# A change to a kernel

A Trainium2 kernel in raw Bass. Each change is traced through the code before it is run; then its result is given, and at the end why.

## The inputs

From the reference program:

~~~python
D_MODEL = 1024
BATCH = 1
SEQ = 2048
DEPTH = 2
DEC_BATCH = 8
DEC_SEQ = 4
PAST_LEN = 2048
PAGE_SIZE = 128
MIX_WIDTH = D_MODEL
RWKV_WIDTH = MIX_WIDTH // 2
RWKV_HEAD_DIM = 64
RWKV_HEADS = RWKV_WIDTH // RWKV_HEAD_DIM
DECAY_RANK = 64
ICLR_RANK = 64
DIFF_WIDTH = MIX_WIDTH - RWKV_WIDTH
DIFF_HEAD_DIM = 64
DIFF_K_DIM = 2 * DIFF_HEAD_DIM
DIFF_V_DIM = 2 * DIFF_HEAD_DIM
DIFF_HEADS = DIFF_WIDTH // DIFF_V_DIM
DIFF_QK = DIFF_HEADS * DIFF_K_DIM
SHIFT_COLS = 3 * RWKV_WIDTH + DECAY_RANK + ICLR_RANK
IN_COLS = SHIFT_COLS + RWKV_WIDTH + 2 * DIFF_QK + DIFF_WIDTH + DIFF_WIDTH
Q_BLOCK = 128
RMS_EPS = 1e-6
SUBLN_EPS = 1e-5
GN_EPS = 64e-5
kernel_name = "hymba_rwkv7_diffattn_step"
~~~

The reference program's inputs, by name, type and shape:

~~~text
x_prompt: float32 [1, 2048, 1024]
x_sample: float32 [8, 4, 1024]
cache_k: float32 [2, 160, 128, 4, 128]
cache_v: float32 [2, 160, 128, 4, 128]
page_table: int32 [8, 16]
state_rwkv: float32 [2, 8, 8, 64, 64]
state_shift: float32 [2, 8, 1664]
norm_w: float32 [2, 1024]
w_in: float32 [2, 1024, 4224]
shift_mu: float32 [2, 1664]
decay_w0: float32 [2, 512]
decay_lora_b: float32 [2, 64, 512]
iclr_a0: float32 [2, 512]
iclr_lora_b: float32 [2, 64, 512]
key_k: float32 [2, 512]
key_a: float32 [2, 512]
bonus_r_k: float32 [2, 8, 64]
lnx_w: float32 [2, 512]
lnx_b: float32 [2, 512]
lam_q1: float32 [2, 64]
lam_k1: float32 [2, 64]
lam_q2: float32 [2, 64]
lam_k2: float32 [2, 64]
subln_w: float32 [2, 128]
w_out: float32 [2, 1024, 1024]
final_norm_w: float32 [1024]
~~~

## The kernel

This version passes the check below. Parts that the changes do not touch are left out, as marked.

~~~python
import math
from contextlib import ExitStack
import concourse.bass as bass
from concourse import mybir
from concourse.alu_op_type import AluOpType as ALU
ACT = mybir.ActivationFunctionType
AX = mybir.AxisListType
F32 = mybir.dt.float32
F32R = mybir.dt.float32r
I32 = mybir.dt.int32
P = 128
ARENA = 49000
D = 1024
KT = D // P
SEQ = 2048
NS = 32
TOK = SEQ + NS
DEPTH = 2
COLS = 4224
CB = COLS // P
NT = SEQ // P
GRP = 512
# ... lines 23 to 26 left out
CH = 64
NC = GRP // CH
C_LINKS = 2 * 16 + 2 * 16 + 5
LEVELS = (2, 4, 8, 16, 32)
DECAY = math.exp(-0.5)
HEADS = 4
SUBLN_EPS = 1e-5
ORDER = [t for i in range(NT // 2) for t in (i, NT - 1 - i)]
BLOCKS = [i // 4 + 1 for i in ORDER]
FIRST = [sum(BLOCKS[:i]) for i in range(NT + 1)]
# ... lines 37 to 40 left out
class Mark:
    def __init__(self, sem, per, unit=1, credit=0):
        self.sem, self.per, self.unit, self.credit, self.j = sem, per, unit, credit, 0
    def inc(self, ins):
        ins.then_inc(self.sem, self.unit)
        self.j += 1
    def link(self, eng, n, ins):
        self.inc(ins)
        self.wait(eng, n, self.j)
    def wait(self, eng, n, j):
        assert 0 < j <= self.per
        eng.wait_ge(self.sem, (n * self.per + j + self.credit) * self.unit)
        if eng is Mark.pe and not isinstance(n, int):
            eng.sem_inc(Mark.tick, 1)
# ... lines 55 to 57 left out
    def wait_ge(self, eng, n, j):
        if isinstance(n, int) and n == 0:
            return
        eng.wait_ge(self.sem, ((n - 1) * self.per + j) * self.unit)
# ... lines 62 to 84 left out
def build(nc, ins, outs):
# ... lines 86 to 89 left out
    with ctx:
# ... lines 91 to 96 left out
        psum = ps("psum", [P, 8, 512])
# ... lines 98 to 105 left out
        bank = [psum[:, i, :] for i in range(8)]
        ident = sb("ident", [P, P])
# ... lines 108 to 129 left out
        xt, ht = cv(2, D), cv(2, D)
        sqj, st = cv(D), cv(8)
# ... lines 132 to 136 left out
        a_xs = [sem("a_x0"), sem("a_x1")]
        a_ssq, a_var, a_rstd, a_h, a_tr, a_ev, a_nw = [sem("a_" + n) for n in ("ssq", "var", "rstd", "h", "tr", "ev", "nw")]
# ... lines 139 to 146 left out
        B_bd, K_bd, R_bd = cv(NC, P), cv(NC, P), cv(2, NC, P)
        SMB, SMK = cv(NC, 2, P), cv(NC, 2, P)
        A_tok, Bh_tok, Kh_tok = cv(NC, P), cv(NC, P), cv(NC, P)
        bd_zero = arena[:, bd0:cv.at]
        prm, dpr, lwp = cv(4, 16), cv(4, 8), cv(4, 2, P)
        raw, rawl, gate, lin = cv(3, GRP + 1), cv(GRP + 1), cv(GRP), cv(GRP)
        cop, xk, xr = cv(4, GRP), cv(GRP), cv(GRP)
        ld, ta, L = cv(GRP), cv(GRP), cv(GRP)
        E, Ei = cv(2, NC, CH + 1), cv(GRP)
        kkr, kks, rn, kkn, kf, bb, rkb = [cv(GRP) for _ in range(7)]
        bv, sg = cv(2, GRP), cv(2, GRP)
        RAV, BKh, kst = cv(NC, 3, CH), cv(NC, 2, CH), cv(2, GRP)
        X, XT, Yl = cv(NC, P), cv(NC, P), cv(NC, P)
        V_tok, MV, Uv, U, WT = cv(NC, CH), cv(NC, CH), cv(NC, CH), cv(NC, CH), cv(NC, P)
        Z = cv(4, 2, CH)
        yc, ysq, ysb, mix = cv(GRP), cv(GRP), cv(GRP), cv(GRP)
        fst = cv(4, NC)
        mS, mR, mX1, mL, ones_b = cv(P), cv(GRP), cv(P), cv(len(LEVELS), P), cv(P)
        r_sems = []
        def mark(name, per, unit=1, credit=0):
            m = Mark(psem("r_" + name), per, unit, credit)
            r_sems.append(m.sem)
            return m
        NL = len(LEVELS)
# ... lines 171 to 181 stand in the diff
        x0t, xx, xt_ok = mark("xt_first", 4), mark("x_added", 2 * NL), mark("xt_copied", 2 * NL)
        avE, bkE = mark("av_out", 1), mark("bk_out", 1)
        yP, yD, xP, tP = mark("y_made", 2 * NL), mark("y_masked", 2 * NL), mark("x_made", 2 * NL), mark("x_turned", 2 * NL)
        mvP, mvA, wtP, wtA, uvP, uvA = [mark(n, 1) for n in ("mv_made", "mv_out", "wt_made", "wt_out", "uv_made", "uv_out")]
        uP, uD, zP, zD, yAll = mark("u_made", NC), mark("u_summed", NC), mark("z_made", NC), mark("z_new", NC), mark("y_all", 1)
        F_SUM, F_NEG, F_YC, F_VAR, F_REC, F_YN, F_Y2, F_MIX = range(1, 9)
        fD, fA, fP = mark("post_vector", 8), mark("post_scalar", 4), mark("post_tensor", 1)
        FA_SQ, FA_RT, FA_C0, FA_C1 = range(1, 5)
        hs = lambda h: slice(64 * h, 64 * h + 64)
        c8 = lambda v: v.rearrange("p (c t) -> p c t", c=NC)
        c4b = lambda g: bank[g].rearrange("p (c t) -> p c t", c=4)
        gq = lambda g: slice(4 * g, 4 * g + 4)
# ... lines 194 to 200 left out
        def dyn(start, n):
            return slice(start, start + n) if isinstance(start, int) else bass.ds(start, n)
        def rwkv_sync(sp, l):
            for dst, src in ((mS, "mS"), (mR, "mR"), (mX1, "mX1"), (mL, "mL"), (ones_b, "ones_b")):
                sp.dma_start(dst, ins[src]).then_inc(r_cst, 16)
            sp.dma_start(prm[:, :, :], ins["prm"][bass.ds(l * 4, 4)].rearrange("c p k -> p c k")).then_inc(r_cst, 16)
            sp.dma_start(lwp[:, :, :, :], ins["lorap"][bass.ds(l, 1)].rearrange("l p c a k -> (l p) c a k")).then_inc(r_cst, 16)
            def pair(s_, p_):
                if p_ is None:
                    return
                n, cb, tg = p_
                if cb == 0:
                    free_lora.wait_before(sp, tg)
                    sp.dma_start(rawl[:, :], PT[bass.ds(l * COLS + 12 * P, P), dyn(tg * GRP, GRP + 1)]).then_inc(r_inl, 16)
                free_raw.wait_before(sp, n)
                for j in (1, 0, 2):
                    sp.dma_start(raw[:, j, :], PT[bass.ds(l * COLS + (j * RW + cb * P), P), dyn(tg * GRP, GRP + 1)]).then_inc(r_in, 16)
                pD.wait_ge(sp, n, sD_SG)
# ... lines 219 to 225 stand in the diff
                    act.wait_ge(r_inl, (tg + 1) * 16)
                    lA.inc(act.activation(cop[:, 3, :], rawl[:, 1:GRP + 1], ACT.Copy, scale=dpr[:, 0, 3:4]))
                act.wait_ge(r_in, (n + 1) * 48)
                for j in (1, 0, 2):
                    pA.inc(act.activation(cop[:, j, :], raw[:, j, 1:GRP + 1], ACT.Copy, scale=dpr[:, cb, j:j + 1]))
                if cb == 0:
                    lD.wait(act, tg, 1)
                    lA.inc(act.activation(lin[0:64, :], lin[0:64, :], ACT.Tanh))
                    lA.close()
# ... lines 235 to 248 stand in the diff
                if k == 0:
                    fD.wait(act, n, F_YC)
                    fA.inc(act.activation(ysq[:, :], yc[:, :], ACT.Square))
                elif k == 1:
                    fD.wait(act, n, F_VAR)
                    fA.inc(act.activation(fst[:, 2, :], fst[:, 1, :], ACT.Sqrt, bias=eps_gn[:, :], scale=1.0 / CH))
                elif k == 2:
                    fP.wait(act, n, 1)
                    for h in range(2):
                        fA.inc(act.activation(c8(ysb[hs(h), :]), psum[0:64, 6:8, :].rearrange("p b (c q) -> p (b c) q", c=4)[:, :, hs(h)], ACT.Copy))
                    fA.close()
                elif k == 3:
                    fD.wait(act, n, F_MIX)
                    act.dma_start(MT[cb * P:(cb + 1) * P, dyn(tg * GRP, GRP)], mix[:, :]).then_inc(r_out, 16)
            def pair(s_, p_):
                if p_:
                    prep(p_)
                    n = p_[0]
                    scK.wait(act, n, 1)
                    kcp.inc(act.activation(kst[:, 0, :], bank[2], ACT.Copy))
                    for g in range(2):
                        tP.wait(act, n, g + 1)
                        xt_ok.inc(act.activation(X[:, gq(g), :], c4b(g), ACT.Copy))
                    scK.wait(act, n, 2)
                    kcp.inc(act.activation(kst[:, 1, :], bank[3], ACT.Copy))
                    tAV.wait(act, n, 1)
                    tw4 = psum[:, 4:6, :].rearrange("p b (c q) -> p (b c) q", c=4)
                    act.activation(A_tok[0:64, :, 0:64], tw4[0:64, :, 0:64], ACT.Copy)
                    act.activation(A_tok[64:128, :, 64:128], tw4[0:64, :, 64:128], ACT.Copy)
                    act.activation(V_tok[0:64, :, :], tw4[64:128, :, 0:64], ACT.Copy)
                    avE.inc(act.activation(V_tok[64:128, :, :], tw4[64:128, :, 64:128], ACT.Copy))
# ... lines 280 to 282 left out
                if p_:
                    tBK.wait(act, n, 1)
                    tw6 = psum[:, 6:8, :].rearrange("p b (c q) -> p (b c) q", c=4)
                    act.activation(Bh_tok[0:64, :, 0:64], tw6[0:64, :, 0:64], ACT.Copy)
                    act.activation(Bh_tok[64:128, :, 64:128], tw6[0:64, :, 64:128], ACT.Copy)
                    act.activation(Kh_tok[0:64, :, 0:64], tw6[64:128, :, 0:64], ACT.Copy)
                    bkE.inc(act.activation(Kh_tok[64:128, :, 64:128], tw6[64:128, :, 64:128], ACT.Copy))
                    mvP.wait(act, n, 1)
                    mvA.inc(act.activation(MV[:, :, :], c8(bank[4]), ACT.Copy))
                    for v in range(NL - 1):
                        for g in range(2):
                            tP.wait(act, n, 2 * v + g + 3)
                            xt_ok.inc(act.activation(XT[:, gq(g), :], c4b(g), ACT.Copy))
# ... lines 296 to 298 left out
                    for g in range(2):
                        w_ = act.activation(WT[:, gq(g), :], c4b(g), ACT.Copy)
                    wtA.inc(w_)
                    uvP.wait(act, n, 1)
                    uvA.inc(act.activation(Uv[:, :, :], c8(bank[5]), ACT.Copy))
                    for m in (kcp, xt_ok, avE, bkE, mvA, wtA, uvA):
                        m.close()
                elif s_:
                    post(s_, 2)
                if s_:
                    post(s_, 3)
            units(act, pair)
            for c in range(4):
                act.dma_start(outs["sp"][bass.ds(l * RW + c * P, P), :], Z[:, c, 0, :]).then_inc(r_out, 16)
# ... lines 313 to 319 stand in the diff
                    return
                n, cb, tg = p_
                q = cb % 2
                smK.wait_ge(pool, n, 2)
                pD.wait(pool, n, sD_XK)
                pG.link(pool, n, pool.tensor_tensor(kkr[:, :], xk[:, :], prm[:, cb, 6:7].to_broadcast([P, GRP]), ALU.mult))
                pG.inc(pool.tensor_tensor(kks[:, :], kkr[:, :], kkr[:, :], ALU.mult))
                pA.wait(pool, n, sA_E)
                pG.link(pool, n, pool.tensor_tensor(RAV[:, :, 0, :], c8(xr[:, :]), E[:, q, :, 1:CH + 1], ALU.mult))
                for h in range(2):
                    r_ = pool.tensor_tensor(R_bd[hs(h), q, :, hs(h)], c8(xr[hs(h), :]), E[hs(h), q, :, 1:CH + 1], ALU.mult)
                pG.inc(r_)
                pA.wait(pool, n, sA_EI)
                pD.wait(pool, n, sD_KF2)
                for h in range(2):
                    pG.inc(pool.tensor_tensor(K_bd[hs(h), :, hs(h)], c8(kf[hs(h), :]), c8(Ei[hs(h), :]), ALU.mult))
                pG.wait(pool, n, sG_K1)
                pD.wait(pool, n, sD_B1)
                for h in range(2):
                    pe_ = E[hs(h), q, :, CH:CH + 1].to_broadcast([64, NC, CH])
                    pool.tensor_tensor(BKh[hs(h), :, 0, :], B_bd[hs(h), :, hs(h)], pe_, ALU.mult)
                    b_ = pool.tensor_tensor(BKh[hs(h), :, 1, :], K_bd[hs(h), :, hs(h)], pe_, ALU.mult)
                pG.link(pool, n, b_)
                pD.wait(pool, n, sD_BV)
                pG.link(pool, n, pool.tensor_tensor(bv[:, q, :], bv[:, q, :], prm[:, cb, 10:11].to_broadcast([P, GRP]), ALU.add))
                pG.close()
                for g in range(2):
                    kcp.wait(pool, n, g + 1)
                    for h in range(2):
                        k_ = pool.tensor_tensor(SMK[hs(h), gq(g), :, hs(h)], kst[hs(h), g, :].rearrange("p (c x t) -> p c x t", c=4, x=2),
                                                mS[hs(h), :].rearrange("p (x t) -> p x t", x=2).unsqueeze(1).to_broadcast([64, 4, 2, 64]), ALU.mult)
# ... lines 351 to 353 left out
        def rwkv_vector(dve, l):
            free_raw.grant(dve)
            free_lora.grant(dve)
            dve.sem_inc(r_out, 16)
            dve.wait_ge(r_cst, 16 * 7)
            dve.memset(Z[:, :, :, :], 0.0)
# ... lines 360 to 366 stand in the diff
                def mixed(out, j, mu, prev):
                    pA.wait(dve, n, j)
                    return dve.scalar_tensor_tensor(out, prev, prm[:, cb, mu:mu + 1], cop[:, mu, :], ALU.mult, ALU.add)
                if k == sD_XK:
                    if cb == 0:
                        lA.wait(dve, tg, 1)
                        lD.inc(dve.scalar_tensor_tensor(lin[:, :], rawl[:, 0:GRP], prm[:, 0, 3:4], cop[:, 3, :], ALU.mult, ALU.add))
                        lD.wait(dve, tg, 1)
                        dve.sem_inc(free_lora.sem, 1)
                        lD.close()
                    i_ = mixed(xk[:, :], sA_CK, 1, raw[:, 1, 0:GRP])
                elif k == sD_XR:
                    i_ = mixed(xr[:, :], sA_CR, 0, raw[:, 0, 0:GRP])
                elif k == sD_XV:
# ... lines 381 to 415 stand in the diff
                elif k == sD_BB:
                    i_ = dve.scalar_tensor_tensor(bb[:, :], ta[:, :], 1.0, kkn[:, :], ALU.add, ALU.mult)
                elif k in (sD_B0, sD_B1):
                    h = k - sD_B0
                    pD.wait(dve, n, sD_BB)
                    i_ = dve.scalar_tensor_tensor(B_bd[hs(h), :, hs(h)], c8(bb[hs(h), :]), 0.5, c8(Ei[hs(h), :]), ALU.mult, ALU.mult)
                elif k == sD_BV:
                    pP.wait(dve, n, sP_BO)
                    i_ = dve.tensor_tensor(c8(bv[:, q, :]), c8(bank[7]), RAV[:, :, 2, :], ALU.mult)
                pD.inc(i_)
            def chain(s_, c, half):
# ... lines 427 to 430 left out
                else:
                    zP.wait(dve, n, c + 1)
                    if c:
                        zD.wait(dve, n, c)
                    zD.inc(dve.scalar_tensor_tensor(Z[:, cb, (c + 1) % 2, :], Z[:, cb, c % 2, :], E[:, cb % 2, c, CH:CH + 1],
                                                    bank[1][:, c * CH:(c + 1) * CH], ALU.mult, ALU.add))
            def post(s_, k):
                n, cb, tg = s_
                bc = lambda v: v.unsqueeze(2).to_broadcast([P, NC, CH])
                if k == F_SUM:
                    yAll.wait(dve, n, 1)
                    i_ = dve.tensor_reduce(fst[:, 0, :], c8(bank[3]), AX.X, ALU.add)
                elif k == F_NEG:
                    fD.wait(dve, n, F_SUM)
                    i_ = dve.tensor_scalar(fst[:, 0, :], fst[:, 0, :], 1.0 / CH, None, ALU.mult)
                elif k == F_YC:
                    fD.wait(dve, n, F_NEG)
                    i_ = dve.tensor_tensor(c8(yc[:, :]), c8(bank[3]), bc(fst[:, 0, :]), ALU.subtract)
                elif k == F_VAR:
                    fA.wait(dve, n, FA_SQ)
                    i_ = dve.tensor_reduce(fst[:, 1, :], c8(ysq[:, :]), AX.X, ALU.add)
                elif k == F_REC:
                    fA.wait(dve, n, FA_RT)
                    i_ = dve.reciprocal(fst[:, 3, :], fst[:, 2, :])
                elif k == F_YN:
                    fD.wait(dve, n, F_REC)
                    i_ = dve.tensor_tensor(c8(yc[:, :]), c8(yc[:, :]), bc(fst[:, 3, :]), ALU.mult)
                elif k == F_Y2:
                    fA.wait(dve, n, FA_C1)
                    pG.wait(dve, n, sG_BV)
                    i_ = dve.scalar_tensor_tensor(ysb[:, :], ysb[:, :], prm[:, cb, 9:10], bv[:, cb % 2, :], ALU.mult, ALU.add)
                elif k == F_MIX:
                    fD.wait(dve, n, F_Y2)
                    dve.wait_ge(r_out, (n + 1) * 16)
                    i_ = dve.scalar_tensor_tensor(mix[:, :], sg[:, cb % 2, :], 0.5, ysb[:, :], ALU.mult, ALU.mult)
                fD.inc(i_)
            def pair(s_, p_):
                todo = list(range(1, sD_BV + 1)) if p_ else []
                for c in range(NC if s_ else 0):
                    for half in range(2):
                        chain(s_, c, half)
                        if todo:
                            prep(p_, todo.pop(0))
                for k in todo:
                    prep(p_, k)
# ... lines 476 to 478 left out
                if p_:
                    n = p_[0]
                    for g in range(2):
                        scB.wait(dve, n, g + 1)
                        for h in range(2):
                            i_ = dve.tensor_tensor(SMB[hs(h), gq(g), :, hs(h)], bank[g][hs(h)].rearrange("p (c x t) -> p c x t", c=4, x=2),
                                                   mS[hs(h), :].rearrange("p (x t) -> p x t", x=2).unsqueeze(1).to_broadcast([64, 4, 2, 64]), ALU.mult)
                        smB.inc(i_)
                    wide = lambda m: m.unsqueeze(1).to_broadcast([P, 4, P])
                    for g in range(2):
                        smB.wait(dve, n, g + 1)
                        x0t.link(dve, n, dve.tensor_tensor(XT[:, gq(g), :], SMB[:, gq(g), 1, :], wide(mX1[:, :]), ALU.mult))
                        x0t.inc(dve.tensor_tensor(XT[:, gq(g), :], XT[:, gq(g), :], wide(ident[:, :]), ALU.add))
                    for v in range(NL):
# ... lines 493 to 498 stand in the diff
                            xP.wait(dve, n, 2 * v + g + 1)
                            dst = X if v < NL - 1 else XT
                            if v < NL - 1:
                                xt_ok.wait(dve, n, 2 * v + g + 1) if v == 0 else xx.wait(dve, n, 2 * v - 1 + g)
                            else:
# ... lines 504 to 511 left out
                    for m in (pD, smB, x0t, yD, xx):
                        m.close()
                elif s_:
                    for k in range(F_VAR, F_MIX + 1):
                        post(s_, k)
                if s_:
                    for m in (uD, zD, fD):
                        m.close()
# ... lines 520 to 526 stand in the diff
                    if cb == 0:
                        lA.wait(pe, tg, 2)
                    i_ = pe.matmul(bank[4], lwp[:, cb, 0, :], lin[:, :], start=True, stop=True)
                elif k == sP_ZA:
# ... lines 531 to 537 stand in the diff
                pP.inc(i_)
            def chain(s_, c, half):
                n, cb, tg = s_
                col = slice(c * CH, (c + 1) * CH)
                zc = Z[:, cb, c % 2, :]
                if half == 0:
                    if c:
                        zD.wait(pe, n, c)
# ... lines 546 to 549 left out
                else:
# ... lines 551 to 553 left out
                    if c == NC - 1:
# ... lines 555 to 558 left out
                return mm
            def turn(g, out, src):
                for c in range(4 * g, 4 * g + 4):
                    mm = pe.transpose(out[:, (c - 4 * g) * P:(c - 4 * g + 1) * P], src(c), ident[:, :])
                return mm
            def pair(s_, p_):
# ... lines 565 to 577 stand in the diff
                    if p_:
                        bkE.wait(pe, p_[0], 1)
                    for c in range(NC):
                        mm = pe.transpose(bank[6 + c // 4][0:64, (c % 4) * P:(c % 4 + 1) * P], yc[:, c * CH:(c + 1) * CH], ident[:, :])
                    fP.inc(mm)
                if p_:
                    n = p_[0]
                    pD.wait(pe, n, sD_B1)
                    pG.wait(pe, n, sG_R)
                    for g in range(2):
                        scB.inc(group(g, bank[g], lambda c: B_bd[:, c, :], lambda c: RAV[:, c, 0:2, :]))
                    pG.wait(pe, n, sG_K1)
                    scK.inc(group(0, bank[2], lambda c: K_bd[:, c, :], lambda c: RAV[:, c, 0:2, :]))
                    pA.wait(pe, n, sA_TA)
                    for g in range(2):
                        mm = turn(g, bank[4 + g], lambda c: RAV[:, c, 1:3, :])
                    tAV.inc(mm)
                    for g in range(2):
# ... lines 596 to 600 left out
                    pG.wait(pe, n, sG_BH)
                    pD.wait(pe, n, sD_BV)
# ... lines 603 to 605 left out
                    for v in range(NL):
# ... lines 607 to 609 left out
                        if v == 0:
                            avE.wait(pe, n, 1)
                            smK.wait(pe, n, 2)
                            for c in range(NC):
# ... lines 614 to 633 left out
                    for c in range(NC):
# ... lines 635 to 638 left out
                    for m in (pP, scB, tAV, scK, tBK, yP, xP, mvP, wtP, uvP):
# ... lines 640 to 649 left out
        kT, qz, vT, vtok = cv(SEQ), cv(2, SEQ), cv(SEQ), cv(NT, P)
        cg, csg, cmix = cv(SEQ), cv(SEQ), cv(SEQ)
        S = cv(3, 2, SEQ)
        PT_ = cv(2, NT, P)
        O, osq = cv(NT, P), cv(P)
        mxp, nm, l12, cc_, ssq, fs = cv(2, 2, 8), cv(2, 2), cv(NT, 2), cv(2, 2), cv(NT), cv(NT)
# ... lines 656 to 663 left out
        NB = FIRST[NT]
# ... lines 665 to 669 left out
        mx_ok, ex_ok, cb_ok = cmark("max", NT), cmark("exp", NT), cmark("diff", NT)
        pt_ok, pa_ok = cmark("turned", NB), cmark("turned_out", NB)
        pv_ok, o_ok, on_ok = cmark("pv", NT), cmark("o_out", NT), cmark("o_scaled", 4)
        rt_ok, ot_ok, oe_ok = cmark("root", 1), cmark("o_turned", 4), cmark("head", 4, credit=4)
        gt_ok, sg_ok = cmark("gate_tanh", 1), cmark("gate", 1)
# ... lines 675 to 691 left out
        def attn_scalar(act, l):
            act.wait_ge(c_lam.sem, 1)
            act.activation(lamv[:, 2:4], lamv[:, 0:2], ACT.Exp).then_inc(c_lam.sem, 1)
            with act.Fori(0, HEADS) as h:
                for g in range(4):
                    vt_ok.wait(act, h, g + 1)
                    ve_ok.inc(act.activation(vtok[:, 4 * g:4 * g + 4, :], bank[6 + g % 2].rearrange("p (c t) -> p c t", c=4), ACT.Copy))
                def exp(s_, a):
# ... lines 700 to 703 left out
                    return act.activation(S[:, s_ % 3, a, 0:w], S[:, s_ % 3, a, 0:w], ACT.Exp, bias=nm[:, s_ % 2, a:a + 1], accum_out=l12[:, i, a:a + 1])
                for s_ in range(NT + 2):
                    exps = [0, 1] if 1 <= s_ <= NT else []
                    nb = BLOCKS[s_ - 2] if s_ >= 2 else 0
                    for j in range(max(nb, 2)):
# ... lines 709 to 712 left out
                        if j < nb:
# ... lines 714 to 716 left out
                            pa_ok.inc(act.activation(PT_[:, s_ % 2, 4 * j:4 * j + w, :], bank[4 + G % 2][:, 0:w * P].rearrange("p (c t) -> p c t", t=P), ACT.Copy))
                    if s_ >= 2:
                        i = ORDER[s_ - 2]
                        pv_ok.wait(act, h, s_ - 1)
                        act.activation(O[:, i, :], bank[6 + s_ % 2][:, 0:P], ACT.Copy)
                        o_ok.inc(act.activation(osq[:, :], bank[6 + s_ % 2][:, 0:P], ACT.Square, accum_out=ssq[:, i:i + 1]))
                    if s_ == 3:
                        act.wait_ge(c_g.sem, (h + 1) * 16)
                        gt_ok.inc(act.activation(csg[:, :], cg[:, :], ACT.Tanh, scale=0.5))
                cl.wait(act, h, C_LINKS - 1)
                rt_ok.inc(act.activation(fs[:, :], fs[:, :], ACT.Sqrt))
# ... lines 728 to 732 left out
        def attn_vector(dve, l):
# ... lines 734 to 743 left out
            lk(dve.tensor_tensor(lamv[:, 4:5], lamv[:, 3:4], lamv[:, 2:3], ALU.subtract), 2)
            lk(dve.tensor_tensor(lamv[:, 5:6], lamv[:, 4:5], sub[:, 1:2], ALU.subtract), 3)
            lk(dve.tensor_scalar(sub[:, 3:4], sub[:, 0:1], sub[:, 2:3], 0.5, ALU.mult, ALU.mult), 4)
            dve.sem_inc(tick, 1)
            with dve.Fori(0, HEADS) as h:
                def scores_out(s_, j):
# ... lines 750 to 752 left out
                    for a in range(2):
                        ps_ = bank[2 * (J % 2) + a]
                        if w:
                            x_ = dve.tensor_scalar(S[:, s_ % 3, a, j * GRP:j * GRP + w], ps_[:, 0:w], 0.125, NEG, ALU.mult, ALU.max, accum_out=mxp[:, s_ % 2, a, j:j + 1])
# ... lines 757 to 784 left out
                o_ok.wait(dve, h, NT)
# ... lines 786 to 879 left out
            def tile(i, t, u, n):
                sp.wait_ge(d_y, t + 1)
                sp.dma_start(mt[u][:, :, 0:n], MT[:, dslice(t, n)].rearrange("(k p) t -> p k t", p=P)).then_inc(d_mt[u], 16)
                sp.wait_ge(d_xs[u], (i + 1) * 16)
                sp.dma_start(xo[0:n, u, :], xcur[dslice(t, n), :]).then_inc(d_mt[u], 16)
            each_tile(sp, tile)
        def out_scalar(act, l):
            for s_ in d_xs + d_ys:
                act.sem_inc(s_, 16)
            def tile(i, t, u, n):
                act.wait_ge(d_res, t + 1)
                act.dma_start(xcur[dslice(t, n), :], xo[0:n, u, :]).then_inc(d_xs[u], 16)
                act.activation(osq2[0:n, :], xo[0:n, u, :], ACT.Square, accum_out=ost2[0:n, u:u + 1]).then_inc(d_ssq, 1)
                act.wait_ge(d_ssq, t + 1)
                act.activation(ost2[0:n, 2 + u:3 + u], ost2[0:n, u:u + 1], ACT.Sqrt, bias=eps_rms[0:n, :], scale=1.0 / D).then_inc(d_rt, 1)
                act.wait_ge(d_y, t + 3)
                act.dma_start(outs["y"][dslice(t, n), :], yo[0:n, u, :]).then_inc(d_ys[u], 16)
            each_tile(act, tile)
            for u in range(2):
                act.wait_ge(d_xs[u], 16 * (NT // 2 + 2 - u))
                act.wait_ge(d_ys[u], 16 * (NT // 2 + 2 - u))
        def out_vector(dve, l):
            dve.sem_inc(d_y, 2)
            dve.wait_ge(d_cst, 32)
            def tile(i, t, u, n):
                dve.wait_ge(d_mt[u], (i + 1) * 32)
                dve.wait_ge(d_mm, t + 1)
                for q in range(2):
                    r_ = dve.tensor_tensor(xo[0:n, u, q * GRP:(q + 1) * GRP], bank[2 * u + q][0:n, :], xo[0:n, u, q * GRP:(q + 1) * GRP], ALU.add)
                r_.then_inc(d_res, 1)
                dve.wait_ge(d_rt, t + 1)
                dve.reciprocal(ost2[0:n, 4 + u:5 + u], ost2[0:n, 2 + u:3 + u]).then_inc(d_rc, 1)
                dve.wait_ge(d_rc, t + 1)
                dve.wait_ge(d_ys[u], (i + 1) * 16)
                dve.scalar_tensor_tensor(yo[0:n, u, :], xo[0:n, u, :], ost2[0:n, 4 + u:5 + u], fw[0:n, :], ALU.mult, ALU.mult).then_inc(d_y, 1)
# ... lines 915 to 918 left out
            def tile(i, t, u, n):
                pe.wait_ge(d_mt[u], (i + 1) * 32)
                pe.wait_ge(d_y, t + 1)
                for q in range(2):
                    for k in range(KT):
                        mm = pe.matmul(bank[2 * u + q][0:n, :], mt[u][:, k, 0:n], wo[:, k, q * GRP:(q + 1) * GRP], start=(k == 0), stop=(k == KT - 1))
                mm.then_inc(d_mm, 1)
# ... lines 926 to 962 left out
        def rsmp_scalar(act, l):
# ... lines 964 to 966 left out
            act.activation(t_tw[0:64, :], t_dif[0:64, 12, :], ACT.Tanh).then_inc(t_a, 1)
            act.wait_ge(t_d, 5)
            act.activation(t_zw[:, :, :], t_zw[:, :, :], ACT.Tanh, scale=0.5).then_inc(t_a, 1)
            act.wait_ge(t_d, 6)
            act.activation(t_ta[:, :, :], t_ta[:, :, :], ACT.Tanh, scale=0.5).then_inc(t_a, 1)
            act.wait_ge(t_p, P_SS)
            act.activation(t_rn[:, :, :], bank[2][:, 0:P].rearrange("p (c t) -> p c t", c=4), ACT.Sqrt).then_inc(t_a, 1)
            act.wait_ge(t_d, 8)
            act.activation(t_E[:, :, :, 1:5].rearrange("p c b t -> p (c b) t"), t_L[:, :].rearrange("p (g t) -> p g t", t=4), ACT.Exp).then_inc(t_a, 1)
            act.activation(t_Ei[:, :, :], t_L[:, :].rearrange("p (c t) -> p c t", c=4), ACT.Exp, scale=-1.0).then_inc(t_a, 1)
            act.activation(t_sg[:, :, :], t_gate[:, :, :], ACT.Tanh, scale=0.5).then_inc(t_a, 1)
            act.wait_ge(t_p, P_AV)
            act.activation(t_AVt[0:64, :, :], bank[4][0:64].rearrange("p (c t) -> p c t", c=4), ACT.Copy).then_inc(t_a, 1)
            act.wait_ge(t_p, P_BK)
            act.activation(t_BKt[0:64, :, :], bank[7][0:64].rearrange("p (c t) -> p c t", c=4), ACT.Copy).then_inc(t_a, 1)
            act.wait_ge(t_p, P_MV)
            act.activation(t_MV[0:NS, :, :], bank[0][0:NS].rearrange("p (c t) -> p c t", c=8), ACT.Copy).then_inc(t_a, 1)
            act.wait_ge(t_p, P_WT)
            act.activation(t_WR[:, :, :, 0:4].rearrange("p c b t -> p (c b) t"), bank[1][:, 0:P].rearrange("p (g t) -> p g t", t=4), ACT.Copy).then_inc(t_a, 1)
            act.wait_ge(t_p, P_UT)
            act.activation(grp(t_UT[:, :, :]), bank[2][:, 0:256].rearrange("p (g t) -> p g t", t=8)[:, :, 0:4], ACT.Copy).then_inc(t_a, 1)
            act.wait_ge(t_p, P_U)
            act.activation(t_AVt[0:NS, :, :], bank[3][0:NS].rearrange("p (c t) -> p c t", c=4), ACT.Copy).then_inc(t_a, 1)
            act.wait_ge(t_p, P_YD)
            act.activation(grp(t_y[:, :, :]), bank[2][:, 0:256].rearrange("p (g t) -> p g t", t=8)[:, :, 4:8], ACT.Copy).then_inc(t_a, 1)
            act.wait_ge(t_d, T_YC)
            act.activation(t_ys[:, :, :], t_yc[:, :, :], ACT.Square).then_inc(t_a, 1)
            act.wait_ge(t_p, P_VAR)
            act.activation(t_rs[:, :, :], bank[1][:, 0:P].rearrange("p (c t) -> p c t", c=4), ACT.Sqrt, bias=eps_gn[:, :]).then_inc(t_a, 1)
# ... lines 996 to 1093 left out
        def rsmp_tensor(pe, l):
            hs = lambda h: slice(64 * h, 64 * h + 64)
# ... lines 1096 to 1223 left out
        def satt_scalar(act, l):
# ... lines 1225 to 1229 left out
            act.activation(vt_s[0:NS, :], bank[0][0:NS], ACT.Copy).then_inc(u_pa.sem, 1)
            act.wait_ge(u_q.sem, 2)
            act.sem_inc(tick, 1)
            with act.Fori(0, 8) as b:
# ... lines 1234 to 1247 left out
                act.activation(PTs[:, :, :], bank[0].rearrange("p (j r) -> p j r", j=NP), ACT.Copy)
                tc_ok.inc(act.activation(PTn[0:NS, :], bank[1][0:NS, 0:NS], ACT.Copy))
                pv2.wait(act, b, 1)
                ob_ok.inc(act.activation(Ob[0:NS, :], bank[2][0:NS], ACT.Copy))
                of_ok.wait(act, b, 1)
                os_ok.inc(act.activation(O_s[:, :, bass.ds(b * 4, 4)], diag(bank[0]), ACT.Copy))
# ... lines 1254 to 1256 left out
            act.activation(ors[:, :, :], bank[0][:, 0:P].rearrange("p (c t) -> p c t", c=4), ACT.Sqrt, bias=u_lamv[:, 6:7], scale=1.0 / P).then_inc(u_pa.sem, 1)
            act.activation(sg_s[:, :, :], g_s[:, :, :], ACT.Tanh, scale=0.5).then_inc(u_pa.sem, 1)
# ... lines 1259 to 1264 left out
        def satt_vector(dve, l):
# ... lines 1266 to 1277 left out
            for a in range(2):
                for h in range(4):
                    r = slice(64 * a, 64 * a + 64)
# ... lines 1281 to 1286 left out
            lk(dve.tensor_tensor(u_lamv[:, 4:5], u_lamv[:, 3:4], u_lamv[:, 2:3], ALU.subtract))
            lk(dve.tensor_tensor(u_lamv[:, 5:6], u_lamv[:, 4:5], u_sub[:, 1:2], ALU.subtract))
# ... lines 1289 to 1292 left out
            with dve.Fori(0, 8) as b:
# ... lines 1294 to 1300 left out
                n_ok.link(dve, b, p2)
                dve.tensor_reduce(u_st[0:NS, 0:1], Pn[0:NS, :], AX.X, ALU.max)
                sc2.wait(dve, b, 4)
                ul.link(dve, b, dve.tensor_reduce(u_st[0:NS, 1:2], psum[0:NS, 4:8, :], AX.XY, ALU.max))
                ul.link(dve, b, dve.tensor_tensor(u_st[0:NS, 1:2], u_st[0:NS, 0:1], u_st[0:NS, 1:2], ALU.max))
                m_ok.inc(dve.tensor_scalar(u_st[0:NS, 2:3], u_st[0:NS, 1:2], -0.125, None, ALU.mult))
                e2_ok.wait(dve, b, 1)
                ul.link(dve, b, dve.tensor_tensor(u_st[0:NS, 5:6], u_st[0:NS, 3:4], u_st[0:NS, 4:5], ALU.add))
                ul.link(dve, b, dve.reciprocal(u_st[0:NS, 5:6], u_st[0:NS, 5:6]))
# ... lines 1310 to 1317 left out
            lk(dve.reciprocal(ors[:, :, :], ors[:, :, :]))
# ... lines 1319 to 1322 left out
        def satt_tensor(pe, l):
            kt_ok.grant(pe)
            pe.wait_ge(u_in.sem, 16 * 11)
            for h in range(4):
                mm = pe.transpose(bank[0][0:NS, h * P:(h + 1) * P], vT_s[:, h, :], ident[:, :])
# ... lines 1328 to 1331 left out
            with pe.Fori(0, 8) as b:
# ... lines 1333 to 1342 left out
                for p in range(NP):
# ... lines 1344 to 1351 left out
                    for h in range(4):
                        mm = pe.transpose(bank[p % 2][:, h * P:(h + 1) * P], kpg[:, p % KS, h * P:(h + 1) * P], ident[:, :])
# ... lines 1354 to 1359 left out
                for j in range(NP):
                    pe.transpose(bank[0][:, j * NS:(j + 1) * NS], Pq[0:NS, j * PG:(j + 1) * PG], ident[0:NS, 0:NS])
                tt_ok.inc(pe.transpose(bank[1][0:NS, 0:NS], Pn[0:NS, :], ident[0:NS, 0:NS]))
# ... lines 1363 to 1377 left out
        ph = Phases(nc, arrive, go, tick, [a_xs + [a_ssq, a_var, a_rstd, a_h, a_tr, a_ev, a_hi, a_nw], p_w + [p_w1, p_ws, p_z, p_mm, p_evA, p_evD] + p_st, r_sems, c_sems, t_sems, u_sems, d_sems], 7)
        block = ctx.enter_context(nc.Block())
        def tcols(t, n):
            return slice(t * P, t * P + n) if isinstance(t, int) else bass.ds(t * P, n)
        @block.sync
        def _(sp):
            sp.dma_start(ident[:, :], ins["ident"]).then_inc(c_ld, 16)
            sp.dma_start(xcur, x_in).then_inc(c_ld, 16)
            sp.wait_ge(c_ld, 32)
            with sp.Fori(0, DEPTH) as l:
                sp.dma_start(nw[:, :], norm_w[bass.ds(l, 1)].rearrange("l p k -> (l p) k")).then_inc(a_nw, 16)
                with sp.Fori(0, NT // 2) as i:
                    for u in range(2):
                        sp.wait_ge(a_h, i * 2 + (u + 1))
                        sp.dma_start(xt[:, u, :], xcur[bass.ds((i * 2 + u) * P, P), :]).then_inc(a_xs[u], 16)
                sp.wait_ge(a_h, NT + 1)
                sp.dma_start(xt[0:NS, 0, :], xcur[SEQ:TOK, :]).then_inc(a_xs[0], 16)
# ... lines 1395 to 1410 left out
        @block.scalar
        def _(act):
            act.wait_ge(c_ld, 32)
            act.wait_ge(c_eps, 2)
            with act.Fori(0, DEPTH) as l:
# ... lines 1416 to 1423 stand in the diff
                    act.wait_ge(a_tr, (t + 1) * 2)
                    act.activation(ht[0:n, u, :], xt[0:n, u, :], ACT.Copy, scale=st[0:n, 4 + u:5 + u]).then_inc(a_h, 1)
                    for q in range(2):
                        act.wait_ge(a_tr, t * 2 + (q + 1 + 4))
                        act.activation(h_hi[:, 4 * q:4 * q + 4, tcols(t, n)], bank[2 * u + q].rearrange("p (k t) -> p k t", k=4)[:, :, 0:n], ACT.Copy).then_inc(a_hi, 1)
                with act.Fori(0, NT // 2) as i:
                    for u in range(2):
                        tile(i, i * 2 + u, u, P)
                tile(NT // 2, NT, 0, NS)
# ... lines 1433 to 1437 left out
                with act.Fori(0, CB // 3) as j:
                    for u in range(3):
                        b = j * 3 + u
                        act.wait_ge(p_st[u], (j + 1) * 16)
                        for g in (0, 2, 4):
                            n = TG
                            act.wait_ge(p_mm, b * 5 + (g + 1 + 15))
                            act.activation(ost[u][:, 1 + g * TG:1 + g * TG + n], bank[g][:, 0:n], ACT.Copy).then_inc(p_evA, 1)
# ... lines 1446 to 1462 left out
        def _(pool):
            pool.memset(eps_rms[:, :], RMS_EPS).then_inc(c_eps, 1)
            pool.memset(eps_gn[:, :], GN_EPS).then_inc(c_eps, 1)
            with pool.Fori(0, DEPTH) as l:
# ... lines 1467 to 1469 left out
                with pool.Fori(0, CB // 3) as j:
                    for u in range(3):
                        b = j * 3 + u
                        nwb = nw[:, :].unsqueeze(2).to_broadcast([P, KT, P])
# ... lines 1474 to 1478 left out
                        pool.tensor_tensor(w_lo[u][:, :, :], wb[u][:, :, :], w_hi[u][:, :, :].bitcast(F32), ALU.subtract).then_inc(p_ws, 1)
# ... lines 1480 to 1483 left out
                rsmp_gpsimd(pool, l)
                ph.end(pool, l, 4)
                ph.end(pool, l, 5)
                ph.end(pool, l, 6)
        @block.vector
# ... lines 1489 to 1495 stand in the diff
                        dve.wait_ge(a_hi, t * 2 + (q + 1))
                        dve.tensor_tensor(h_lo[:, 4 * q:4 * q + 4, tcols(t, n)], bank[2 * u + q].rearrange("p (k t) -> p k t", k=4)[:, :, 0:n],
# ... lines 1498 to 1505 stand in the diff
                    dve.memset(ost[u][:, 0:1], 0.0).then_inc(p_z, 1)
                with dve.Fori(0, CB // 3) as j:
                    for u in range(3):
                        b = j * 3 + u
                        dve.wait_ge(p_st[u], (j + 1) * 16)
# ... lines 1511 to 1525 left out
        def _(pe):
            pe.wait_ge(c_ld, 32)
            with pe.Fori(0, DEPTH) as l:
                pe.sem_inc(a_tr, 4)
                def tile(t, u, n):
                    pe.wait_ge(a_h, t + 3)
                    for q in range(2):
                        pe.wait_ge(a_ev, t * 2 + (q + 1))
                        for k in range(4):
                            mm = pe.transpose(bank[2 * u + q][:, k * P:k * P + n], ht[0:n, u, (4 * q + k) * P:(4 * q + k + 1) * P], ident[0:n, 0:n])
                        mm.then_inc(a_tr, 1)
                with pe.Fori(0, NT // 2) as i:
                    for u in range(2):
                        tile(i * 2 + u, u, P)
                tile(NT, 0, NS)
                ph.end(pe, l, 0)
                pe.sem_inc(p_mm, 15)
                with pe.Fori(0, CB // 3) as j:
                    for u in range(3):
                        b = j * 3 + u
                        pe.wait_ge(p_ws, b + 4)
                        for g in range(5):
# ... lines 1548 to 1551 left out
                            col = slice(g * TG, (g + 1) * TG)
# ... lines 1553 to 1569 left out
def kernel(**inputs):
# ... lines 1571 to 1584 left out
    arr["prm"] = pr.reshape(DEPTH * 4, P, 16)
    lo = np.concatenate([f["decay_lora_b"], f["iclr_lora_b"]], 1)
    arr["lora"] = lo.reshape(DEPTH, P, 4, P).transpose(0, 2, 1, 3).reshape(DEPTH * 4, P, P)
    s_, t_ = np.arange(CH)[:, None], np.arange(CH)[None, :]
# ... lines 1589 to 1600 left out
    arr["ones_b"] = c_(np.kron(np.eye(2), np.ones((64, 64))))
# ... lines 1602 to 1613 left out
    s_, t_ = np.arange(NS)[:, None], np.arange(NS)[None, :]
# ... lines 1615 to 1630 left out
    arr["ident"] = np.eye(P, dtype=np.float32)
    nc = bacc.Bacc("TRN2", target_bir_lowering=False, num_devices=1)
    arrays, ins, outs = {}, {}, {}
    for n, a in arr.items():
        a = np.ascontiguousarray(a)
        arrays["in_" + n] = a
        ins[n] = nc.dram_tensor("in_" + n, a.shape, mybir.dt.from_np(a.dtype), kind="ExternalInput").ap()
# ... lines 1638 to 1648 left out
    hs = pt[:, :1664, SEQ + 1:].reshape(DEPTH, 1664, 8, 4)[:, :, :, 3].transpose(0, 2, 1)
    state = lambda a, b: a.reshape(DEPTH, 8, 64, b, 64).transpose(0, 3, 1, 4, 2)
    return (g["y"][:SEQ].reshape(1, SEQ, D), g["y"][SEQ:].reshape(8, 4, D), kp, vp, state(g["sp"], 1), hp,
            ks, vs, state(g["ss"], 8), hs)
~~~

## The check

Each version is built for the chip and then run in the instruction-level simulator with its race detector on. The run must end, and the outputs must be finite and agree with the reference within bounds. A version can fail by a data race, a semaphore race, a deadlock, NaN or inf, wrong values, a read of memory that it has not written, or a refusal by the build. The simulator fills memory that was never written with NaN and refuses most reads of bytes that still belong to an earlier tile. The race detector takes semaphore waits and drains, with what follows from them, as order. Queue order serves between TensorE's matmuls and transposes, except in the row-tile case below; on another engine it does not order a compute instruction's write after an earlier compute instruction's read, whatever the distance. It also counts as data races, when nothing orders them, two engines on one PSUM bank and 32-partition quadrant, reads included; two matmuls from different row tiles of one tiling mode into one bank and quadrant; and two Pool instructions in which different Q7 cores both read or both write the same 16 partitions, the cores being counted from each operand's start partition. A wait on an engine's compute instruction covers its earlier compute instructions. Most reads of SBUF or PSUM bytes last written under another tensor's name are refused, padding included.

## Change 1, to the kernel above

~~~diff
--- before.py
+++ after.py
@@ -171,11 +171,11 @@
         r_cst, r_in, r_inl, r_g, r_out = [mark(n, 1, 16).sem for n in ("cst", "in", "in_lora", "in_gate", "out")]
         r_once = mark("once", 1).sem
         free_raw, free_lora = mark("raw_free", 1, credit=1), mark("lora_free", 1, credit=1)
-        sA_CK, sA_CR, sA_CV, sA_TG, sA_TW, sA_TA, sA_E, sA_EI, sA_NRM = range(1, 10)
-        sD_XK, sD_XR, sD_XV, sD_SG, sD_LD, sD_SCAN, sD_KF1, sD_KF2, sD_RKB, sD_MAX, sD_REC1, sD_REC2, sD_KKN, sD_A, sD_BB, sD_B0, sD_B1, sD_BV = range(1, 19)
+        sA_CK, sA_CR, sA_CV, sA_TG, sA_TW, sA_LD, sA_TA, sA_KF, sA_E, sA_EI, sA_NRM = range(1, 12)
+        sD_XK, sD_XR, sD_XV, sD_SCAN, sD_KF2, sD_RKB, sD_MAX, sD_REC, sD_KKN, sD_A, sD_BB, sD_B0, sD_B1, sD_BV, sD_SG = range(1, 16)
         sG_KKR, sG_SQ, sG_R, sG_RB, sG_K0, sG_K1, sG_BH, sG_BV = range(1, 9)
-        sP_ZW, sP_ZA, sP_SS, sP_BO = range(1, 5)
-        pA, pD, pG, pP = mark("prep_scalar", 9), mark("prep_vector", 18), mark("prep_gpsimd", 8), mark("prep_tensor", 4)
+        sP_ZW, sP_ZA, sP_SS, sP_NB, sP_BO = range(1, 6)
+        pA, pD, pG, pP = mark("prep_scalar", 11), mark("prep_vector", 15), mark("prep_gpsimd", 8), mark("prep_tensor", 5)
         lA, lD = mark("lora_scalar", 2), mark("lora_vector", 1)
         scB, tAV, scK, tBK = mark("scores_b", 2), mark("turned_av", 1), mark("scores_k", 2), mark("turned_bk", 1)
         smB, kcp, smK = mark("masked_b", 2), mark("copied_k", 2), mark("masked_k", 2)
@@ -219,7 +219,7 @@
                 sp.dma_start(gate[:, :], PT[bass.ds(l * COLS + (GATE_ROW + cb * P), P), dyn(tg * GRP + 1, GRP)]).then_inc(r_g, 16)
             units(sp, pair)
         def rwkv_scalar(act, l):
-            act.wait_ge(r_once, 4)
+            act.wait_ge(r_once, 5)
             def prep(p_):
                 n, cb, tg = p_
                 if cb == 0:
@@ -235,14 +235,16 @@
                 act.wait_ge(r_g, (n + 1) * 16)
                 pA.inc(act.activation(sg[:, cb % 2, :], gate[:, :], ACT.Tanh, scale=0.5))
                 pP.wait(act, n, sP_ZW)
-                pA.inc(act.activation(ld[:, :], bank[4], ACT.Tanh, bias=dpr[:, cb, 4:5], scale=0.5))
+                pA.link(act, n, act.activation(ld[:, :], bank[4], ACT.Tanh, bias=dpr[:, cb, 4:5], scale=0.5))
+                pA.inc(act.activation(ld[:, :], ld[:, :], ACT.Copy, bias=-0.5 * DECAY, scale=-0.5 * DECAY))
                 pP.wait(act, n, sP_ZA)
-                pA.inc(act.activation(ta[:, :], bank[5], ACT.Tanh, bias=dpr[:, cb, 5:6], scale=0.5))
+                pA.link(act, n, act.activation(ta[:, :], bank[5], ACT.Tanh, bias=dpr[:, cb, 5:6], scale=0.5))
+                pA.inc(act.activation(kf[:, :], ta[:, :], ACT.Identity, bias=dpr[:, cb, 7:8], scale=dpr[:, cb, 6:7]))
                 pD.wait(act, n, sD_SCAN)
                 pA.inc(act.activation(E[:, cb % 2, :, 1:CH + 1], c8(L[:, :]), ACT.Exp))
                 pA.inc(act.activation(Ei[:, :], L[:, :], ACT.Exp, scale=-1.0))
                 pP.wait(act, n, sP_SS)
-                pA.inc(act.activation(rn[:, :], bank[6], ACT.Sqrt))
+                pA.inc(act.activation(rn[:, 0:8], bank[6][:, 0:8], ACT.Sqrt))
                 pA.close()
             def post(s_, k):
                 n, cb, tg = s_
@@ -313,7 +315,7 @@
             act.wait_ge(r_out, 16 * 21)
         def rwkv_gpsimd(pool, l):
             pool.memset(bd_zero[:, :], 0.0).then_inc(r_once, 1)
-            pool.wait_ge(r_once, 4)
+            pool.wait_ge(r_once, 5)
             pool.memset(E[:, :, :, 0:1], 1.0)
             def pair(s_, p_):
                 if p_ is None:
@@ -360,7 +362,8 @@
             dve.tensor_scalar(dpr[:, :, 0:4], prm[:, :, 0:4], -1.0, 1.0, ALU.mult, ALU.add).then_inc(r_once, 1)
             dve.tensor_scalar(dpr[:, :, 4:6], prm[:, :, 4:6], 0.5, None, ALU.mult).then_inc(r_once, 1)
             dve.tensor_scalar(dpr[:, :, 6:7], prm[:, :, 7:8], 0.5, None, ALU.mult).then_inc(r_once, 1)
-            dve.wait_ge(r_once, 4)
+            dve.tensor_scalar(dpr[:, :, 7:8], prm[:, :, 7:8], -0.5, 1.0, ALU.mult, ALU.add).then_inc(r_once, 1)
+            dve.wait_ge(r_once, 5)
             def prep(p_, k):
                 n, cb, tg = p_
                 q = cb % 2
@@ -381,35 +384,29 @@
                     pA.wait(dve, n, sA_CV)
                     i_ = dve.scalar_tensor_tensor(RAV[:, :, 2, :], c8(raw[:, 2, 0:GRP]), prm[:, cb, 2:3], c8(cop[:, 2, :]), ALU.mult, ALU.add)
                 elif k == sD_SG:
+                    pD.wait(dve, n, sD_BV)
+                    pA.wait(dve, n, sA_TG)
+                    i_ = dve.scalar_tensor_tensor(sg[:, q, :], sg[:, q, :], 1.0, gate[:, :], ALU.add, ALU.mult)
+                elif k == sD_SCAN:
                     pD.wait(dve, n, sD_XV)
                     dve.sem_inc(free_raw.sem, 1)
-                    pA.wait(dve, n, sA_TG)
-                    i_ = dve.scalar_tensor_tensor(sg[:, q, :], sg[:, q, :], 1.0, gate[:, :], ALU.add, ALU.mult)
-                elif k == sD_LD:
-                    pA.wait(dve, n, sA_TW)
-                    i_ = dve.tensor_scalar(ld[:, :], ld[:, :], 1.0, -0.5 * DECAY, ALU.add, ALU.mult)
-                elif k == sD_SCAN:
-                    pD.wait(dve, n, sD_LD)
+                    pA.wait(dve, n, sA_LD)
                     i_ = dve.tensor_tensor_scan(L[:, :], mR[:, :], ld[:, :], 0.0, ALU.mult, ALU.add)
-                elif k == sD_KF1:
-                    pA.wait(dve, n, sA_TA)
-                    i_ = dve.tensor_scalar(kf[:, :], ta[:, :], 1.0, dpr[:, cb, 6:7], ALU.subtract, ALU.mult)
                 elif k == sD_KF2:
-                    pD.wait(dve, n, sD_KF1)
-                    i_ = dve.scalar_tensor_tensor(kf[:, :], kf[:, :], 1.0, xk[:, :], ALU.add, ALU.mult)
+                    pA.wait(dve, n, sA_KF)
+                    i_ = dve.tensor_tensor(kf[:, :], kf[:, :], xk[:, :], ALU.mult)
                 elif k == sD_RKB:
                     pD.wait(dve, n, sD_KF2)
                     i_ = dve.scalar_tensor_tensor(rkb[:, :], xr[:, :], prm[:, cb, 8:9], kf[:, :], ALU.mult, ALU.mult)
                 elif k == sD_MAX:
                     pA.wait(dve, n, sA_NRM)
-                    i_ = dve.tensor_scalar(rn[:, :], rn[:, :], 1e-12, None, ALU.max)
-                elif k in (sD_REC1, sD_REC2):
+                    i_ = dve.tensor_scalar(rn[:, 0:8], rn[:, 0:8], 1e-12, None, ALU.max)
+                elif k == sD_REC:
                     pD.wait(dve, n, sD_MAX)
-                    w = slice(0, 256) if k == sD_REC1 else slice(256, 512)
-                    i_ = dve.reciprocal(rn[:, w], rn[:, w])
+                    i_ = dve.reciprocal(rn[:, 0:8], rn[:, 0:8])
                 elif k == sD_KKN:
-                    pD.wait(dve, n, sD_REC2)
-                    i_ = dve.tensor_tensor(kkn[:, :], kkr[:, :], rn[:, :], ALU.mult)
+                    pP.wait(dve, n, sP_NB)
+                    i_ = dve.tensor_tensor(kkn[:, :], kkr[:, :], bank[6], ALU.mult)
                 elif k == sD_A:
                     pD.wait(dve, n, sD_KKN)
                     i_ = dve.scalar_tensor_tensor(RAV[:, :, 1, :], c8(kkn[:, :]), -1.0, E[:, q, :, 0:CH], ALU.mult, ALU.mult)
@@ -493,6 +490,8 @@
                         for g in range(2):
                             yP.wait(dve, n, 2 * v + g + 1)
                             yD.inc(dve.tensor_tensor(Yl[:, gq(g), :], c4b(g), wide(mL[:, v, :]), ALU.mult))
+                        if v == 0:
+                            prep(p_, sD_SG)
                         if s_ and v == 0:
                             post(s_, F_VAR)
                         for g in range(2):
@@ -520,7 +519,7 @@
             units(dve, pair)
         def rwkv_tensor(pe, l):
             pe.wait_ge(r_cst, 16 * 7)
-            pe.wait_ge(r_once, 4)
+            pe.wait_ge(r_once, 5)
             def prep(p_, k):
                 n, cb, tg = p_
                 if k == sP_ZW:
@@ -531,7 +530,13 @@
                     i_ = pe.matmul(bank[5], lwp[:, cb, 1, :], lin[:, :], start=True, stop=True)
                 elif k == sP_SS:
                     pG.wait(pe, n, sG_SQ)
-                    i_ = pe.matmul(bank[6], ones_b[:, :], kks[:, :], start=True, stop=True)
+                    for c in range(4):
+                        i_ = pe.matmul(bank[6][:, 2 * c:2 * c + 2], kks[:, c * P:(c + 1) * P], ones_b[:, 0:P:64], start=True, stop=True)
+                elif k == sP_NB:
+                    pD.wait(pe, n, sD_REC)
+                    for c in range(4):
+                        for h in range(2):
+                            i_ = pe.matmul(bank[6][hs(h), c * P:(c + 1) * P], rn[:, 2 * c + h:2 * c + h + 1].to_broadcast([P, 64]), ident[:, :], start=True, stop=True)
                 elif k == sP_BO:
                     pD.wait(pe, n, sD_RKB)
                     i_ = pe.matmul(bank[7], ones_b[:, :], rkb[:, :], start=True, stop=True)
@@ -565,13 +570,13 @@
                 if s_:
                     for c in range(NC):
                         chain(s_, c, 0)
-                        if p_ and c in (1, 2, 3):
+                        if p_ and c in (1, 2, 3, 4):
                             prep(p_, c)
                         if p_ and c == NC - 1:
                             prep(p_, sP_BO)
                         chain(s_, c, 1)
                 elif p_:
-                    for k in (sP_ZW, sP_ZA, sP_SS, sP_BO):
+                    for k in range(sP_ZW, sP_BO + 1):
                         prep(p_, k)
                 def out_turn():
                     fD.wait(pe, s_[0], F_YN)
@@ -1416,8 +1421,6 @@
                 act.wait_ge(c_ld, 32)
                 act.sem_inc(a_h, 2)
                 def tile(i, t, u, n):
-                    act.wait_ge(a_xs[u], (i + 1) * 16)
-                    act.activation(sqj[0:n, :], xt[0:n, u, :], ACT.Square, accum_out=st[0:n, u:u + 1]).then_inc(a_ssq, 1)
                     act.wait_ge(a_ssq, t + 1)
                     act.activation(st[0:n, 2 + u:3 + u], st[0:n, u:u + 1], ACT.Sqrt, bias=eps_rms[0:n, :], scale=1.0 / D).then_inc(a_var, 1)
                     act.wait_ge(a_rstd, t + 1)
@@ -1489,7 +1492,9 @@
         def _(dve):
             with dve.Fori(0, DEPTH) as l:
                 dve.sem_inc(a_ev, 4)
-                def tile(t, u, n):
+                def tile(i, t, u, n):
+                    dve.wait_ge(a_xs[u], (i + 1) * 16)
+                    dve.scalar_tensor_tensor(sqj[0:n, :], xt[0:n, u, :], 1.0, xt[0:n, u, :], ALU.mult, ALU.mult, accum_out=st[0:n, u:u + 1]).then_inc(a_ssq, 1)
                     dve.wait_ge(a_var, t + 1)
                     dve.reciprocal(st[0:n, 4 + u:5 + u], st[0:n, 2 + u:3 + u]).then_inc(a_rstd, 1)
                     for q in range(2):
@@ -1498,8 +1503,8 @@
                                           h_hi[:, 4 * q:4 * q + 4, tcols(t, n)].bitcast(F32), ALU.subtract).then_inc(a_ev, 1)
                 with dve.Fori(0, NT // 2) as i:
                     for u in range(2):
-                        tile(i * 2 + u, u, P)
-                tile(NT, 0, NS)
+                        tile(i, i * 2 + u, u, P)
+                tile(NT // 2, NT, 0, NS)
                 ph.end(dve, l, 0)
                 dve.sem_inc(p_evD, 2)
                 for u in range(3):
~~~

### Trace

1. Hunks in order.
 - Marks: pA 9→11, pD 18→15 with sD_SG last, pP 4→5 with sP_NB.
 - rwkv_scalar: r_once target 5. ld and ta are each a link plus a second activation (Copy with immediate bias; Identity into kf). The Sqrt covers only rn[:, 0:8] from bank[6][:, 0:8].
 - rwkv_gpsimd, rwkv_vector, rwkv_tensor: r_once target 5. A new write goes to dpr[:, :, 7:8].
 - rwkv_vector prep: LD, KF1 and REC2 removed; free_raw moved into SCAN; KF2, MAX, REC and KKN rewritten; SG moved into the v loop.
 - rwkv_tensor: SS becomes four N=2 matmuls, NB eight matmuls into bank[6]; slots c in (1,2,3,4).
 - Norm phase: the square moves from ScalarE to VectorE (a_xs, a_ssq, sqj, st).

2. Mark counts.
 - Scalar incs: three cop, TG, TW, LD, TA, KF, E, EI, NRM = 11. Issue order j in (1,0,2) gives CK, CR, CV = 1, 2, 3, as named.
 - Vector: `range(1, sD_BV + 1)` is 1..14, then SG is 15, all before `m.close()`.
 - Tensor: ZW, ZA, SS, NB from c = 1..4, then BO at c = 7, five in order. The branch without s_ runs range(1, 6).
 - r_once: one gpsimd memset plus four tensor_scalar = 5, and all four waiting engines ask for 5.

3. Can the interleave deadlock? VectorE prep k follows its chain step k-1 (c=(k-1)//2, half=(k-1)%2).
 - SCAN (4) follows chain(1,1) and needs LD, from ZW at PE c=1, before PE's chain(1,1).
 - KF2 (5) follows chain(2,0) and needs ZA, which PE issues right after its chain(2,0).
 - MAX (7) follows chain(3,0). NRM needs SS after PE chain(3,0), whose zD wait of 3 is already met.
 - REC (8) follows chain(3,1). PE chain(4,0) needs zD 4, which precedes REC, and NB then waits for REC.
 - KKN (9) follows chain(4,0) and needs NB, which sits after PE chain(4,0).
 - BV (14) follows chain(6,1). BO stands after PE chain(7,0), whose zD 7 is met. No cycle appears in printed lines; the chain bodies are partly left out.

4. Is the late SG safe for sync? `pD.wait_ge(sp, n, sD_SG)` waits n*15, all of unit n-1. SG of n-1 needs only BV and TG of n-1, never the gate load of n. Gate is reloaded only after SG, which itself waited for TG. So both gate readers are finished.

5. sg readers. F_MIX of unit n reads sg[q] in the next pair, on the same engine as SG. Later self-waits stand between, such as `fD.wait(dve, n, F_Y2)` and pD waits of the next unit, and a wait covers earlier instructions. SG in one pair and F_MIX in that pair use opposite parities. ScalarE rewrites that parity two units later, after its post step 3 waited for F_MIX.

6. free_raw release. SCAN does `pD.wait(dve, n, sD_XV)` before the sem_inc, and XV waited for sA_CV, so raw's ScalarE and VectorE readers are done.

7. ld: tanh, then linked Copy gives -0.5*DECAY*t - 0.5*DECAY, equal to the old (t+1)*(-0.5*DECAY). SCAN waits sA_LD. ScalarE overwrites ld only after having waited SCAN of the earlier unit. Does Copy accept a non-zero immediate bias? The Trainium skill's ScalarE page gives out = func(scale*in + bias) with immediate scale and bias, so it is legal on the engine; the builder's own check is unseen.

8. kf: 0.5p*ta + (1 - 0.5p) equals (ta-1)*0.5p + 1, then times xk. Index 7 fits dpr's width of 8 and is written before r_once reaches 5. kf now has a cross-engine writer: could it overtake unit n-1's readers, RKB and the gpsimd K_bd products? ScalarE has waited ZA of n, issued by PE after `pG.wait(pe, n, sG_K1)` and `pD.wait(pe, n, sD_B1)` of n-1. Both are covered. ta's reader BB is covered by that B1 wait.

9. KF2 lost its wait on KF1, which had also covered xk. SCAN's wait on XV, earlier on the same engine, covers XK and XR. RKB waits KF2. rkb's earlier reader BO(n-1) precedes ZA(n) on PE, reached through sA_KF.

10. SS: lhsT is kks[:, 128c..], rhs is ones_b columns 0 and 64, so out[token, h] is the head's sum of squares at columns 2c+h, 8 columns on all 128 partitions. The Sqrt reads exactly those, and MAX, REC stay in them. NB: out[64h+i, j] = sum over k of rn[k, 2c+h]*ident[k, j] = rn[j, 2c+h]. That is the required broadcast, and 4x128 columns by both halves fill bank 6. Each matmul is its own start, so cleared bits harm no accumulation.

11. Bank 6 ordering. NB writes after REC, which follows NRM's ScalarE read. KKN reads after sP_NB. The next PE writer, the tBK turns, follows `pD.wait(pe, n, sD_BV)`. NB's two halves are column tiles with K=128, hence not different row tiles. rn is rewritten by NRM(n) after SS(n), whose semaphore covers NB(n-1). bank[6] is KKN's sole PSUM input, legal for VectorE. kkr arrives through NB, SS, sG_SQ.

12. Downstream: A reads E, B0 reads Ei, BB reads ta; MAX's wait on sA_NRM (11) covers E, EI and TA. A waits KKN, which also serves BB. The bank 4/5 turns wait sA_TA (7), after both PSUM reads.

13. Norm phase. Removed from ScalarE: the a_xs wait. VectorE now waits (i+1)*16, first trip 16, tail with i=8, u=0: 144, matching nine loads of slot 0. ScalarE reads xt after a_ssq, which carries a_xs. The load of tile t waits a_h t+1, with credit 2 meaning tile t-2 finished; that tile's h followed a_rstd, issued after VectorE's read. sqj and st[u] rewrites follow earlier a_var waits. Order a_ssq, a_var, a_rstd, a_h, a_tr, a_hi has no back edge.

14. accum_out on scalar_tensor_tensor must sum. The attention's tensor_scalar with ALU.max accumulates a max, raising the question whether this form would multiply, giving wrong values. The Trainium skill does not say what this accumulator does. The natural reading is a sum, but no printed line settles it.

15. Operand form: the stationary rn column broadcast has step 0, and ones_b steps by 64 elements; both are free-dimension steps inside their tensors. Starts are fp32-aligned, output partitions begin at 0 or 64. No stated rule refuses them, though the builder is unseen.

16. Weighing: no ordering fault, count mismatch or formula error emerges. The riskiest new access is KKN's read of bank 6, closed by `pP.wait(dve, n, sP_NB)` and, towards the next PE write, the sD_BV wait. Residual risk lies in the accumulator meaning and builder acceptance of Copy's bias or the step-0 weights. The forecast is a pass.

Verdict before the run: it passes the check (chance of passing: 84 in 100).

### Result

The version failed with a data race.

~~~text
PsumBankConflict: PSUM bank conflict (core 0): DVE READ(psum) and the earlier PE WRITE(psum) both use PSUM bank 1, partitions 0-31, and nothing orders them: the earlier instruction is PE instruction #4358 and engine DVE is only synchronized with PE instructions through #4349.
Prior Instruction I-7228 :  PE Matmult out=[dt.float32@psum_set+896:[[4096, 128], [1, 128]]] in=[dt.float32@arena_set+28596:[[49000, 128], [1, 128]], dt.float32@arena_set+896:[[49000, 128], [1, 128]]] start_tensor_calc=True stop_tensor_calc=True tile_size=(128, 128) tile_position=(0, 0)  update:S[phase_sem14]++1
Current Instruction I-3926 : DVE TensorScalarPtr wait:S[phase_sem39]>=R[DVE_tmp_3907] out=[dt.float32@arena_set+36980:[[49000, 128], [1, 64]]] in=[dt.float32@arena_set+37044:[[49000, 128], [1, 64]], dt.float32@arena_set+20587:[[49000, 128], [1, 1]], dt.float32@psum_set+960:[[4096, 128], [1, 64]]] op0=AluOpType.mult reverse0=False op1=AluOpType.add reverse1=False apply_transpose=False is_tensor_scalar_addr=False is_scalar_tensor_tensor=True is_tensor_tensor_scan=False negate_second_output=False  update:S[phase_sem39]++1
~~~

## Trying a fix

VectorE reads psum column 960, `bank[1]` columns 448-511: the `zD` update of `chain` at c = 7. The earlier PE write at 896 is the last matmul of `scB.inc(group(g, bank[g], ...))`, with g = 1, c = 7. PE guards these scores with sD_B1 and sG_R. VectorE issues prep k after chain step k - 1. Formerly sD_B1 = 17 followed all sixteen steps, so it implied the last bank 1 read. The new `sD_XK, sD_XR, ...` numbering makes it 13, issued after chain(6,0). PE may therefore write bank 1 before that read. PE needs all NC counts of `zD` from `s_`. A wait before the group supplies them and keeps the shorter prep; it covers bank 0 too. The sD_BV wait for banks 6 and 7 stays sufficient.

~~~diff
--- before.py
+++ after.py
@@ -590,4 +590,6 @@
                     pD.wait(pe, n, sD_B1)
                     pG.wait(pe, n, sG_R)
+                    if s_:
+                        zD.wait(pe, s_[0], NC)
                     for g in range(2):
                         scB.inc(group(g, bank[g], lambda c: B_bd[:, c, :], lambda c: RAV[:, c, 0:2, :]))
~~~

The wait orders both score groups after the last state update, as the old numbering did. It cannot deadlock: VectorE's last `zD` needs PE's chain(7,1), already issued, and sD_BV needs only sP_BO, issued after chain(7,0). The count NC is within `zD`'s per, and no increment is added. Remaining risks are the accumulator of the moved square, whose values are compared only at the end, and another order hidden in left-out lines. A pass is likely. Chance of passing: 82 in 100.

The patched version passed the check.

The pass confirms that PE lacked an order behind the last bank 1 read; the patched version was not run on a chip. The patch cures the fault and gives up the overlap of the two score groups, and of what PE issues behind them, with VectorE's last chain step; the old numbering did not have it either. "no increment is added" is false for a loop value: `Mark.wait` then does `eng.sem_inc(Mark.tick, 1)` on PE. No other place to mend shows in the printed lines.

## Why change 1 failed

The checker's rule decides the case: two engines on one PSUM bank and 32-partition quadrant need an order between them, reads included. Before the change, the place of B1 behind the whole chain gave it, without a `zD` wait of its own.

The Trainium skill's PSUM page says that such a TensorE write and VectorE read, made at the same time, raise PSUM_COLLISION, and that the read mostly gets wrong data. Here the columns also overlap, so the update could take scores instead of its term. A chip is exposed when timing brings the two together or puts the write ahead of the read (not run).

The trace in hindsight. Step 3 held the needed fact and used it only for deadlock: it put "BV (14) follows chain(6,1)". By the same rule B1 (13) follows chain(6,0), ahead of the last zD. No step asked what the old position, 17 of 18 against 16 chain steps, had been ordering. Steps 11 and 12 followed PE's reuse of bank 6 and banks 4/5; no step visited banks 0 and 1, though for bank 1 the VectorE read and the PE call that writes it stand in printed lines. VectorE's half 0 chain step, and with it any read of bank 0, is left out; the patch's wait covers it because it comes before the last `zD`.

Step 16's "no ordering fault ... emerges" is therefore false, and its choice of KKN's bank 6 read as the riskiest access missed that an untouched read had lost its cover. The doubts left open in steps 7, 14 and 15 are answered for the simulator and build only: the patched version keeps the accumulator form, the Copy bias and the step-0 weights, and it passed.

To carry over. When marks interleaved with another loop are removed or renumbered, recompute where each waited mark falls against that loop. For every wait on it, list the earlier instructions, PSUM reads included, that it used to cover by position.
